# A change to a kernel

A Trainium2 kernel in Tile. Each change is traced through the code before it is run; then its result is given, and at the end why.

## The inputs

From the reference program:

~~~python
D_MODEL = 1024
BATCH = 1
SEQ = 1024
DEPTH = 1
HEAD_DIM = 64
NSA_HEADS = 8
NSA_KV_HEADS = 2
NSA_GROUP = NSA_HEADS // NSA_KV_HEADS
CMP_BLOCK = 32
CMP_STRIDE = 16
CMP_HIDDEN = 256
SLC_BLOCK = 64
N_SELECT = 16
WINDOW = 512
NSA_Q_BLOCK = 64
N_BRANCH = 3
CONV_CHANNELS = 256
CONV_WIDTH = 31
GLA_HEADS = 4
GLA_KEY_DIM = 128
GLA_VALUE_DIM = 256
GLA_GATE_RANK = 16
GLA_TAU = 16.0
GLA_CHUNK = 64
REL_BUCKETS = 32
REL_MAX_DIST = 128
D_FF = -(-8 * D_MODEL // (3 * 256)) * 256
PLE_DIM = 256
EPS = 1e-6
NEG = -1e30
BIG = 1e30
D_MIX = NSA_HEADS * HEAD_DIM + CONV_CHANNELS + GLA_VALUE_DIM
IN_SPLITS = (
    NSA_HEADS * HEAD_DIM,
    NSA_KV_HEADS * HEAD_DIM, NSA_KV_HEADS * HEAD_DIM,
    NSA_KV_HEADS * HEAD_DIM, NSA_KV_HEADS * HEAD_DIM,
    NSA_KV_HEADS * HEAD_DIM, NSA_KV_HEADS * HEAD_DIM,
    NSA_HEADS * N_BRANCH,
    2 * CONV_CHANNELS,
    GLA_KEY_DIM, GLA_KEY_DIM, GLA_VALUE_DIM,
    GLA_GATE_RANK,
    GLA_VALUE_DIM,
)
D_IN = sum(IN_SPLITS)
~~~

The reference program's inputs, by name, type and shape:

~~~text
x: float32 [1, 1024, 1024]
p: float32 [1, 1, 1024, 256]
rel_bias: float32 [32, 8]
mix_norm_g: float32 [1, 1024]
w_in: float32 [1, 1024, 2600]
w_out: float32 [1, 1024, 1024]
cmp_pos_k: float32 [1, 32, 64]
cmp_w1_k: float32 [1, 2048, 256]
cmp_b1_k: float32 [1, 256]
cmp_w2_k: float32 [1, 256, 64]
cmp_pos_v: float32 [1, 32, 64]
cmp_w1_v: float32 [1, 2048, 256]
cmp_b1_v: float32 [1, 256]
cmp_w2_v: float32 [1, 256, 64]
conv_w: float32 [1, 31, 256]
conv_b: float32 [1, 256]
conv_ln_g: float32 [1, 256]
conv_ln_b: float32 [1, 256]
gla_w_alpha: float32 [1, 16, 128]
gla_b_alpha: float32 [1, 128]
gla_norm_g: float32 [1, 256]
ffn_norm_g: float32 [1, 1024]
ffn_w_gate: float32 [1, 1024, 2816]
ffn_w_up: float32 [1, 1024, 2816]
ffn_w_down: float32 [1, 2816, 1024]
ple_norm_g: float32 [1, 1024]
ple_w_gate: float32 [1, 1024, 1024]
ple_w_proj: float32 [1, 256, 1024]
final_norm_g: float32 [1024]
~~~

## The kernel

This version passes the check below. Parts that the changes do not touch are left out, as marked.

~~~python
from contextlib import ExitStack
import numpy as np
import concourse.bass as bass
import concourse.tile as tile
from concourse import mybir
from concourse._compat import with_exitstack
F32 = mybir.dt.float32
F32R = mybir.dt.float32r
I32 = mybir.dt.int32
AF = mybir.ActivationFunctionType
ALU = mybir.AluOpType
AX = mybir.AxisListType
PSUM = bass.MemoryType.PSUM
DRAM = bass.MemoryType.DRAM
S = 1024
D = 1024
P = 128
NT = S // P
KT = D // P
H = 8
HD = 64
FF = 2816
MF = FF // P
EPS = 1e-6
BIG = 1e30
TAPS = 31
NCMP = 63
# ... lines 28 to 31 left out
PAR = {}
_off = 0
for _n, _w in (("mixg", 8), ("ffng", 8), ("pleg", 8), ("convw", 2 * TAPS), ("convb", 2), ("lng", 2), ("lnb", 2),
# ... lines 35 to 38 left out
def _bucket(d):
    n = np.maximum(d, 0)
    nf = np.maximum(n, 1).astype(np.float32)
    large = 16 + (np.log(nf / np.float32(16)) / np.float32(np.log(128 / 16)) * np.float32(16)).astype(np.int32)
    return np.where(n < 16, n, np.minimum(large, 31))
def _constants():
    i = np.arange(P)
    ident = np.eye(P, dtype=np.float32)
    flip = np.ascontiguousarray(ident[:, ::-1])
    same = (i[:, None] // 64) == (i[None, :] // 64)
    up = (same & (i[:, None] <= i[None, :])).astype(np.float32) / 16
    lo = (same & (i[:, None] > i[None, :])).astype(np.float32) / 16
    edge = np.where(i[None, :] <= i[:, None], BIG, 0.0).astype(np.float32)
    t = (np.arange(NT)[None, :] * P + i[:, None])
    end = 16 * np.arange(64) + 31
    cmask = np.where((end[None, None, :] <= t[:, :, None]) & (np.arange(64) < NCMP)[None, None, :], 0.0, BIG)
    rowok = (t >= 31).astype(np.float32)
    cst = np.concatenate([ident, up, lo, rowok], axis=1)
    cst2 = np.concatenate([flip, edge, cmask.reshape(P, 512)], axis=1).astype(np.float32)
    gmask = (same & (i[:, None] <= i[None, :])).astype(np.int32)
    dist = 255 - np.arange(384)
    b = _bucket(dist)
    cm = np.zeros((33, 384), np.float32)
    ok = dist >= 0
    cm[b[ok], np.nonzero(ok)[0]] -= 1.0
    cm[31, ok] += 1.0
    cm[32, ~ok] = BIG
    return cst.astype(np.float32), cst2, gmask, cm
# ... lines 67 to 73 stand in the diff
    mm = nc.tensor.matmul
    const = ctx.enter_context(tc.tile_pool(name="const", bufs=1))
    big = ctx.enter_context(tc.tile_pool(name="big", bufs=NB))
    sm = ctx.enter_context(tc.tile_pool(name="sm", bufs=4))
    psum = ctx.enter_context(tc.tile_pool(name="psum", bufs=1, space=PSUM))
    banks = psum.tile([P, 8, 512], F32, name="banks")
    dram = ctx.enter_context(tc.tile_pool(name="dram", bufs=1, space=DRAM))
    def B(name, dt=F32, shape=(P, 1024)):
        return big.tile(list(shape), dt, name=name, tag="b")
    def SM(name, shape, dt=F32, bufs=4):
        return sm.tile(list(shape), dt, name=name, tag=name, bufs=bufs)
    def M(n, shape, dt=F32):
        return sm.tile(list(shape), dt, name=f"m{n}", tag=f"m{n}", bufs=4 if n == 2 else 6)
    class Ring:
        def __init__(self, lo, hi):
            self.lo, self.hi, self.at = lo, hi, lo
        def __call__(self, n=1):
            if self.at + n > self.hi:
# ... lines 92 to 95 left out
    low, high = Ring(0, 4), Ring(4, 8)
    def f(ap):
        return ap.bitcast(F32)
    def sub(eng, o, i0, i1):
        eng.tensor_tensor(out=o, in0=i0, in1=i1, op=ALU.subtract)
    def pcopy(o, i):
        nc.gpsimd.tensor_scalar(out=o, in0=i, scalar1=1.0, scalar2=0.0, op0=ALU.mult, op1=ALU.add)
    def tap(name, ap):
        if name in dbg:
            nc.sync.dma_start(out=dbg[name], in_=ap)
    cst = const.tile([P, NCST], F32, name="cst")
# ... lines 107 to 111 left out
    pv = {n: par[:, s:e] for n, (s, e) in PAR.items()}
# ... lines 113 to 123 left out
    def rms_rows(x):
        h = B("hrow")
        ss = SM("ss", (P, 1))
        nc.scalar.activation(h, x, AF.Square, accum_out=ss)
        r = rstd_of(ss, D, "r")
        nc.vector.tensor_scalar(out=h, in0=x, scalar1=r, scalar2=None, op0=ALU.mult)
        return h
    def transpose_half(rows, gain, name):
        outs = []
        for kt in range(KT):
            ps = high()
            for j in range(4):
                nc.tensor.transpose(ps[:, j * P:(j + 1) * P], rows[j][:, kt * P:(kt + 1) * P], ident)
            o = B(name, F32R, (P, 2, 512))
            nc.scalar.activation(o[:, 0, :], ps, AF.Copy, scale=gain[:, kt:kt + 1])
            nc.vector.scalar_tensor_tensor(out=o[:, 1, :], in0=ps, scalar=gain[:, kt:kt + 1], in1=f(o[:, 0, :]),
                                           op0=ALU.mult, op1=ALU.subtract)
            outs.append(o)
        return outs
    def load_split(src, width=1024, dve_hi=False):
        nat = B("nat")
        nc.sync.dma_start(out=nat[:, :width], in_=src)
        hi = B("whi", F32R)
        lo_ = B("wlo", F32R)
        if dve_hi:
            nc.vector.tensor_copy(hi[:, :width], nat[:, :width])
        else:
            nc.scalar.copy(hi[:, :width], nat[:, :width])
        sub(nc.vector, lo_[:, :width], nat[:, :width], f(hi[:, :width]))
        return hi, lo_
# ... lines 154 to 158 left out
    def fetch(i):
        if i < len(COL_T) and i not in ready:
            ready[i] = load_split(a["w_t"][i])
    xs = [load_x(t) for t in range(4)]
    hT = [transpose_half([rms_rows(x) for x in xs], pv["mixg"], "hT")]
    fetch(0)
    xs = [load_x(t) for t in range(4, 8)]
    fetch(1)
    hT.append(transpose_half([rms_rows(x) for x in xs], pv["mixg"], "hT"))
    nc.sync.dma_start(out=par[:, 24:], in_=a["par"][:, 24:])
    nc.sync.dma_start(out=cst[:, P:], in_=a["cst"][:, P:])
    gmask = const.tile([P, P], I32, name="gmask")
# ... lines 171 to 181 stand in the diff
                w = slice(kt * P, (kt + 1) * P)
                x = hT[hf][kt]
                mm(o, hi[:, w], x[:, 0, :], start=kt == 0, stop=False)
# ... lines 185 to 197 stand in the diff
        for kt in range(KT):
            x, (wh, wl) = hT[hf][kt], ws[kt]
            mm(ps[:, :n], x[:, 0, c], wh, start=kt == 0, stop=False)
            mm(ps[:, :n], x[:, 0, c], wl, start=False, stop=False)
            mm(ps[:, :n], x[:, 1, c], wh, start=False, stop=kt == KT - 1)
        return ps
    mix = {}
    def mix_tile(kt, hf):
        if (kt, hf) not in mix:
            mix[kt, hf] = B("mix", F32R, (P, 2, 512))
        return mix[kt, hf]
    glu = []
    def glu_tile(c):
        sg = B("sg")
        nc.scalar.activation(sg, mtile(2 * c), AF.Sigmoid)
        h = B("glu")
        nc.vector.tensor_tensor(out=h, in0=mtile(2 * c + 1), in1=sg, op=ALU.mult)
        glu.append(h)
    ycg = dram.tile([4, P, S], F32, name="ycg")
    def conv_taps(c):
        h, w = glu[c], pv["convw"]
        acc = B("acc")
        accs.append(acc)
        nc.vector.tensor_scalar(out=acc, in0=h, scalar1=w[:, c * TAPS + 30:c * TAPS + 31],
                                scalar2=pv["convb"][:, c:c + 1], op0=ALU.mult, op1=ALU.add)
        for j in range(29, -1, -1):
            s = 30 - j
            nc.vector.scalar_tensor_tensor(out=acc[:, s:], in0=h[:, :S - s],
                                           scalar=w[:, c * TAPS + j:c * TAPS + j + 1], in1=acc[:, s:],
                                           op0=ALU.mult, op1=ALU.add)
            yield
    def conv_norm():
        for hf in range(2):
            yn = []
            for j in range(4):
                t = hf * 4 + j
                ps = high()
                for c in range(2):
                    nc.tensor.transpose(ps[:, c * P:(c + 1) * P], accs[c][:, t * P:(t + 1) * P], ident)
                st = SM("bst", (P, 6))
                nc.vector.bn_stats(st, ps[:, :256])
                mv = SM("bmv", (P, 2))
                nc.vector.bn_aggr(mv, st)
                r = rstd_of(mv[:, 1:2], 1, "c")
                nm = SM("nm", (P, 1))
                nc.vector.scalar_tensor_tensor(out=nm, in0=mv[:, 0:1], scalar=-1.0, in1=r, op0=ALU.mult, op1=ALU.mult)
                y = M(1, (P, 256))
                nc.scalar.activation(y, ps[:, :256], AF.Identity, bias=nm, scale=r)
                yn.append(y)
                yield
            for c in range(2):
                ps = high()
                for j in range(4):
                    nc.tensor.transpose(ps[:, j * P:(j + 1) * P], yn[j][:, c * P:(c + 1) * P], ident)
                y = M(2, (P, 512))
                nc.scalar.activation(y, ps, AF.Silu, bias=pv["lnb"][:, c:c + 1], scale=pv["lng"][:, c:c + 1])
                nc.sync.dma_start(out=ycg[c, :, hf * 512:hf * 512 + 512], in_=y)
                yield
    accs = []
    def pump(g, n=1000):
# ... lines 258 to 291 stand in the diff
        for hf in range(2):
            hs = slice(hf * 512, hf * 512 + 512)
            p1 = high()
            for j in range(4):
                nc.tensor.transpose(p1[:17, j * P:(j + 1) * P], ga17[:, hf * 4 + j, :], ident)
            gaT = M(2, (17, 512))
            nc.vector.tensor_copy(gaT, p1[:17, :])
            p2 = high()
# ... lines 300 to 303 left out
        yield
        nc.scalar.activation(ab, ab, AF.Exp, scale=-1.0)
        nc.scalar.activation(ab, ab, AF.Ln, bias=one)
        sub(nc.vector, la, la, ab)
        yield
        ebT, kt, kd = B("ebT"), B("kt"), B("kd")
        for hf in range(2):
            hs = slice(hf * 512, hf * 512 + 512)
            p3 = high()
            for j in range(4):
                mm(p3[:, j * P:(j + 1) * P], la[:, hf * 512 + j * P:hf * 512 + (j + 1) * P], up, start=True, stop=True)
            nc.scalar.activation(ebT[:, hs], p3, AF.Exp)
            p3 = high()
            mm(p3, up, la[:, hs], start=True, stop=True)
            nc.scalar.activation(kt[:, hs], p3, AF.Exp, scale=-1.0)
            p3 = high()
            mm(p3, lo, la[:, hs], start=True, stop=True)
            nc.scalar.activation(kd[:, hs], p3, AF.Exp)
            yield
            gkf = gk_all.rearrange("p t d -> p (t d)")[:, hs]
            nc.vector.tensor_tensor(out=kt[:, hs], in0=kt[:, hs], in1=gkf, op=ALU.mult)
# ... lines 325 to 335 left out
        for t in range(NT):
# ... lines 337 to 365 left out
            for c in range(2):
                n = 2 * t + c
                mm(p7[:, :256], qz[:, c, :], gst[:, n % 3, :], start=c == 0, stop=False)
                if n < 15:
                    for h in range(4):
                        hs, vs = slice(32 * h, 32 * h + 32), slice(64 * h, 64 * h + 64)
                        nc.vector.scalar_tensor_tensor(out=gst[hs, (n + 1) % 3, vs], in0=gst[hs, n % 3, vs],
                                                       scalar=eb[hs, c * 64 + 63:c * 64 + 64],
                                                       in1=p6[c][hs, vs], op0=ALU.mult, op1=ALU.add)
                yield
            for h in range(4):
                vs = slice(64 * h, 64 * h + 64)
                mm(p7[:, vs], aT[:, h * P:(h + 1) * P], gv[:, vs], start=False, stop=h == 3)
            o3 = p7[:, :256].rearrange("p (h d) -> p h d", h=4)
            sq = M(1, (P, 4, 64))
            nc.scalar.activation(sq, o3, AF.Square)
            s4 = SM("gs4", (P, 4))
            nc.vector.tensor_reduce(out=s4, in_=sq, op=ALU.add, axis=AX.X)
            r4 = rstd_of(s4, 64, "g")
            nc.vector.tensor_tensor(out=sq, in0=o3, in1=r4.unsqueeze(2).to_broadcast([P, 4, 64]), op=ALU.mult)
            sqf = sq.rearrange("p h d -> p (h d)")
            nc.gpsimd.tensor_tensor(out=sqf, in0=sqf, in1=grs[t // 4][:, t % 4, :], op=ALU.mult)
            yield
            p8 = high()
            for k in range(2):
                nc.tensor.transpose(p8[:, k * P:(k + 1) * P], sqf[:, k * P:(k + 1) * P], ident)
            if t % 4 == 0:
                yT = SM("yT", (P, 2, 512), bufs=1)
            c0 = (t % 4) * P
            nc.scalar.copy(yT[:, :, c0:c0 + P], p8[:, :256].rearrange("p (k q) -> p k q", k=2))
            if t % 4 == 3:
                hf = t // 4
                for k in range(2):
# ... lines 399 to 405 stand in the diff
        if t % 2 == 0:
            V.append(B("V", F32R, (P, 2, 4, P)))
        v = V[-1][:, t % 2]
        src = ps[:, :256].rearrange("p (g d) -> p g d", d=HD)
# ... lines 410 to 417 stand in the diff
    nc.gpsimd.memset(kc2, 0.0)
    vc2 = [const.tile([P, P], F32R, name=f"vc2_{g}") for g in range(2)]
    for g in range(2):
        nc.gpsimd.memset(f(vc2[g]), 0.0)
    def cmp_ops(which, X):
        ph = [high(), high()]
        for q in range(4):
            w1 = B("w1", F32, (P, 4, 256))
            nc.sync.dma_start(out=w1, in_=a["w1k" if which == 0 else "w1v"][:, q * 1024:(q + 1) * 1024])
# ... lines 427 to 430 left out
            yield
        hid = M(1, (P, 2, 126))
        b1 = pv["b1k" if which == 0 else "b1v"]
        for m in range(2):
            nc.scalar.activation(hid[:, m, :], ph[m][:, :126], AF.Silu, bias=b1[:, m:m + 1])
        w2 = pv["w2k" if which == 0 else "w2v"].rearrange("p (m d) -> p m d", m=2)
        if which == 0:
            pk = high()
            for m in range(2):
                mm(pk[:64, :126], w2[:, m, :], hid[:, m, :], start=m == 0, stop=m == 1)
            src = pk[:64, :126].rearrange("p (g n) -> p g n", g=2)
            nc.scalar.copy(kc2[0:64, :, :NCMP], src)
            nc.scalar.copy(kc2[64:128, :, :NCMP], src)
        else:
            for g in range(2):
                pk = high()
                for m in range(2):
                    mm(pk[:NCMP, :64], hid[:, m, g * NCMP:(g + 1) * NCMP], w2[:, m, :], start=m == 0, stop=m == 1)
                v = vc2[g]
                nc.scalar.copy(v[:NCMP, 0:64], pk[:NCMP, :64])
                sub(nc.vector, v[:NCMP, 64:128], pk[:NCMP, :64], f(v[:NCMP, 0:64]))
                nc.scalar.copy(v[64:64 + NCMP, :], f(v[:NCMP, :]))
        yield
    cmps = []
    for which in range(2):
        ps = mtile(5 + which)
        pos = pv["posk" if which == 0 else "posv"].rearrange("p (u j) -> p u j", u=2)
        X = [B("X", F32, (P, 8, 126)) for _ in range(2)]
        for u in range(2):
            for g in range(2):
                src = ps[g * 64:(g + 1) * 64, :].rearrange("p (n j) -> p j n", j=16)
                for q in range(2):
                    js = slice(q * 8, q * 8 + 8)
                    nc.vector.tensor_tensor(
                        out=X[q][u * 64:(u + 1) * 64, :, g * NCMP:(g + 1) * NCMP],
# ... lines 466 to 471 stand in the diff
        ps = mtile(7 + br)
        k0, k1, kl = B("k0", F32R), B("k1", F32R), B("kl", F32R)
        top, bot = slice(0, 64), slice(64, 128)
        nc.scalar.copy(k0[top], ps[top])
        nc.scalar.copy(k1[bot], ps[bot])
        sub(nc.vector, kl[top], ps[top], f(k0[top]))
        sub(nc.vector, kl[bot], ps[bot], f(k1[bot]))
        nc.scalar.copy(k0[bot], f(k0[top]))
# ... lines 480 to 520 stand in the diff
    for k in range(2):
        nc.gpsimd.memset(tsel[k][:, :768], 0.0)
        nc.gpsimd.memset(twin[k][:, P:384], 0.0)
        pcopy(twin[k][:, :P], edge)
        pcopy(ctab[:, k, :], cmask)
    rag = [B(f"rag{k}", F32R, (P, 2, 3, P)) for k in range(2)]
    for k in range(2):
        nc.gpsimd.memset(f(rag[k][:, :, 1, :]), 0.0)
    def head_setup(h):
        g, r0 = h // 4, 64 * (h % 2)
        src = qf[h // 2][r0:r0 + 64, :]
        qs = B("qst", F32R)
        gh, gl = slice(g * 64, g * 64 + 64), slice((1 - g) * 64, (1 - g) * 64 + 64)
        rr = slice(r0, r0 + 64)
        heads[h] = [qs, None]
        for k in range(2):
            ks = slice(k * 512, k * 512 + 512)
            pcopy(qs[rr, ks], src[:, ks])
            if r0 == g * 64:
                sub(nc.gpsimd, qs[gl, ks], src[:, ks], f(qs[rr, ks]))
            else:
                pcopy(qs[gh, ks], f(qs[rr, ks]))
                sub(nc.gpsimd, qs[rr, ks], src[:, ks], f(qs[rr, ks]))
        b = h % 2
        nc.sync.dma_start(out=tsel[b][:, 768:], in_=nd[h])
        nc.sync.dma_start(out=twin[b][:, 384:640], in_=nd[h])
        nr = tsel[b][:, 768:]
        ct = ctab[:, b, :]
        band = nr[:, 31:256:16]
        pcopy(ct[:, 0:7], band[:, 8:15])
        for qb in range(1, NT):
            o = qb * 64 + 8 * qb - 8
            pcopy(ct[:, o:o + 15], band)
# ... lines 554 to 559 left out
        mn = SM("cmn", (P, NT), bufs=2)
        nc.vector.tensor_reduce(out=mn, in_=sc, op=ALU.min, axis=AX.X)
        nc.gpsimd.tensor_tensor(out=sc, in0=sc, in1=mn.unsqueeze(2).to_broadcast([P, NT, 64]), op=ALU.subtract)
        nc.scalar.activation(sc, sc, AF.Exp, scale=-1.0)
# ... lines 564 to 566 left out
        nc.vector.tensor_tensor(out=cs, in0=cs, in1=gcmp[:, :, h], op=ALU.mult)
        nc.gpsimd.tensor_tensor(out=sc, in0=sc, in1=cs.unsqueeze(2).to_broadcast([P, NT, 64]), op=ALU.mult)
        yield
        pcT = B("pcT", F32R)
        heads[h][1] = pcT
        for hf in range(2):
            ps = tr()
            for j in range(4):
                nc.tensor.transpose(ps[:64, j * P:(j + 1) * P], sc[:, hf * 4 + j, :], ident)
            o = slice(hf * 512, hf * 512 + 512)
            nc.scalar.copy(pcT[0:64, o], ps[:64])
            sub(nc.vector, pcT[64:128, o], ps[:64], f(pcT[0:64, o]))
    def scores(h, qs, qb, ps_out):
        g, b = h // 4, h % 2
        q = qs[:, qb * P:(qb + 1) * P]
        gh = slice(g * 64, g * 64 + 64)
        sums = SM("sums", (P, 2), bufs=6)
        p = None
        for br in range(2):
            kb0 = 0 if br == 0 else max(0, qb - 4)
# ... lines 587 to 591 left out
            while c < off + n:
                e = min(off + n, (c // 512 + 1) * 512)
                segs.append((c, max(e, c + 256)))
                c = e
            for c, e in segs:
                k = slice(kb0 * P + c - off, kb0 * P + e - off)
                mm(ps[:, c:e], q, kdup[br][g][:, k], start=True, stop=False)
                mm(ps[:, c:e], q[gh], klow[br][gh, k], start=False, stop=True)
# ... lines 600 to 613 stand in the diff
        nc.vector.reciprocal(sums, sums)
        for br in range(2):
            kb0 = 0 if br == 0 else max(0, qb - 4)
            n = (qb + 1 - kb0) * P
            nc.gpsimd.tensor_scalar(out=ps_out[br][:, :n], in0=ps_out[br][:, :n], scalar1=sums[:, br:br + 1],
                                    scalar2=gates[:, qb, 3 * h + 1 + br:3 * h + 2 + br], op0=ALU.mult, op1=ALU.mult)
        yield
    def unit_scores(h, j, qs, pp):
        for e in range(2):
# ... lines 623 to 631 stand in the diff
            both = list(range(ka[1], 2 * j + 1))
            edge_kb = ka[0] if ka[0] < ka[1] else None
            batches.append((br, ka, edge_kb, [2 * j + 1]))
            batches += [(br, ka, None, both[i:i + 2]) for i in range(0, len(both), 2)]
        def blk(e, kb, br, ka):
            return pp[e][br][:, (kb - ka[e]) * P:(kb - ka[e] + 1) * P]
        def transposes(br, ka, edge_kb, kbs):
            work = []
            ps = tr()
            if kbs[0] == 2 * j + 1:
                rt = rag[ragn[0] % 2]
                ragn[0] += 1
                if edge_kb is not None:
                    nc.tensor.transpose(ps[:, 0:P], blk(0, edge_kb, br, ka), ident)
                nc.tensor.transpose(ps[:, 2 * P:3 * P], blk(1, kbs[0], br, ka), ident)
                vv = ps[:, :3 * P].rearrange("p (s q) -> p s q", q=P)
                sl = slice(0, 3, 2) if edge_kb is not None else slice(2, 3)
                nc.scalar.copy(rt[:, 0, sl, :], vv[:, sl, :])
                sub(nc.vector, rt[:, 1, sl, :], vv[:, sl, :], f(rt[:, 0, sl, :]))
                if edge_kb is not None:
                    work.append((br, edge_kb, rt[:, 0, 0:2, :], rt[:, 1, 0:2, :]))
                work.append((br, kbs[0], rt[:, 0, 1:3, :], rt[:, 1, 1:3, :]))
            else:
                for m, kb in enumerate(kbs):
                    for e in range(2):
                        nc.tensor.transpose(ps[:, (2 * m + e) * P:(2 * m + e + 1) * P], blk(e, kb, br, ka), ident)
                w = 256 * len(kbs)
                pt = B("pt", F32R, (P, 2, 512))
                nc.scalar.copy(pt[:, 0, :w], ps[:, :w])
                sub(nc.vector, pt[:, 1, :w], ps[:, :w], f(pt[:, 0, :w]))
# ... lines 662 to 699 stand in the diff
            if ib >= nb or (ia < na and ia * nb <= ib * na):
                next(ga, None)
                ia += 1
            else:
                next(gb, None)
# ... lines 705 to 713 stand in the diff
            h, j = units[u]
            if j == 0:
                nxt = head_setup(h + 1) if h + 1 < H else iter(())
# ... lines 717 to 781 stand in the diff
        for n in range(2):
            ns = slice(n * 512, n * 512 + 512)
            ps = high()
            for i in range(2):
                m, (wh, wl) = acts[i][hf], wd[i]
                mm(ps, m[:, 0, c], wh[:, ns], start=i == 0, stop=False)
# ... lines 788 to 810 stand in the diff
    h3 = []
    tp3, ppr = Ring(6, 8), Ring(4, 6)
    def prep(t):
        hr = rms_rows(x1[t])
        th, tl = B("h3h", F32R), B("h3l", F32R)
        for k in range(2):
            ps = tp3()
            for j in range(4):
                nc.tensor.transpose(ps[:, j * P:(j + 1) * P], hr[:, (4 * k + j) * P:(4 * k + j + 1) * P], ident)
            o = slice(k * 512, k * 512 + 512)
            nc.scalar.copy(th[:, o], ps)
# ... lines 822 to 828 stand in the diff
    for t in range(NT):
        c = slice(t * P, (t + 1) * P)
        th, tl = h3[t]
        pn, ph_, pl_ = M(1, (P, 256)), M(1, (P, 256), F32R), M(1, (P, 256), F32R)
        nc.sync.dma_start(out=pn, in_=a["pT"][t])
        nc.scalar.copy(ph_, pn)
        sub(nc.vector, pl_, pn, f(ph_))
        pp_ = ppr(2)
        for n in range(2):
            ns = slice(n * 512, n * 512 + 512)
            for k in range(2):
                ks, (wh, wl) = slice(k * P, (k + 1) * P), wp[k]
                mm(pp_[:, ns], ph_[:, ks], wh[:, ns], start=k == 0, stop=False)
                mm(pp_[:, ns], ph_[:, ks], wl[:, ns], start=False, stop=False)
                mm(pp_[:, ns], pl_[:, ks], wh[:, ns], start=False, stop=k == 1)
        pg = low(2)
        for n in range(2):
            ns = slice(n * 512, n * 512 + 512)
            for kt in range(KT):
                ks = slice(kt * P, (kt + 1) * P)
                wh, wl = wg[kt]
# ... lines 850 to 866 stand in the diff
    def tiles(w):
        k, n = w.shape
        return w.reshape(k // P, P, n // P, P).transpose(2, 1, 0, 3).reshape(n // P, P, k)
    def rows(w):
        k, n = w.shape
        return w.reshape(k // P, P, n).transpose(1, 0, 2).reshape(P, k // P * n)
# ... lines 873 to 881 left out
    w2 = lambda w: rows(w)
    par = {
        "mixg": cols(v["mix_norm_g"][0]), "ffng": cols(v["ffn_norm_g"][0]), "pleg": cols(v["ple_norm_g"][0]),
# ... lines 885 to 891 left out
    cst, cst2, gmask, cm = _constants()
    return {
        "x": v["x"][0], "pT": v["p"][0, 0].reshape(NT, P, 2, P).transpose(0, 3, 2, 1).reshape(NT, P, 256), "rel_bias": v["rel_bias"],
        "w_t": cat([tiles(w_in[:, c:c + P]) for c in COL_T], axis=0),
        "w_a": rows(pick(COL_A)), "w_b": rows(pick(COL_B)), "w_v": rows(pick(COL_V)),
        "w_out": v["w_out"][0], "w1k": w1(v["cmp_w1_k"][0]), "w1v": w1(v["cmp_w1_v"][0]),
        "wal": cat([v["gla_w_alpha"][0], v["gla_b_alpha"]], axis=0),
        "w_g": tiles(v["ffn_w_gate"][0]), "w_u": tiles(v["ffn_w_up"][0]), "w_d": v["ffn_w_down"][0],
# ... lines 900 to 922 left out
~~~

## The check

Each version is built for the chip and then run in the instruction-level simulator with its race detector on. The run must end, and the outputs must be finite and agree with the reference within bounds. A version can fail by a data race, a semaphore race, a deadlock, NaN or inf, wrong values, a read of memory that it has not written, or a refusal by the build. The simulator fills memory that was never written with NaN and refuses most reads of bytes that still belong to an earlier tile. Tile gives a tile its slot at its first write; tiles of one tag take their slots in the order in which the code first writes them, while other ready work may be reordered; a deadlock over slots is found when the kernel is built. The race detector takes semaphore waits and drains, with what follows from them, as order. Queue order serves between TensorE's matmuls and transposes, except in the row-tile case below; on another engine it does not order a compute instruction's write after an earlier compute instruction's read, whatever the distance. It also counts as data races, when nothing orders them, two engines on one PSUM bank and 32-partition quadrant, reads included; two matmuls from different row tiles of one tiling mode into one bank and quadrant; and two Pool instructions in which different Q7 cores both read or both write the same 16 partitions, the cores being counted from each operand's start partition. A wait on an engine's compute instruction covers its earlier compute instructions. Most reads of SBUF or PSUM bytes last written under another tensor's name are refused, padding included.

## Change 1, to the kernel above

~~~diff
--- before.py
+++ after.py
@@ -67,7 +67,8 @@
 NCST = 3 * P + NT
 NB = 43
 RINGS = ((0, 4), (4, 7), (7, 8))
-LOOK = 2
+LOOK = 4
+DEPTH = 2
 @with_exitstack
 def tile_block(ctx: ExitStack, tc: tile.TileContext, a: dict, out: bass.AP, dbg: dict):
     nc = tc.nc
@@ -171,11 +172,11 @@
     nc.sync.dma_start(out=gmask, in_=a["gmask"])
     wal = const.tile([17, P], F32, name="wal")
     nc.sync.dma_start(out=wal, in_=a["wal"])
-    def mtile(i):
+    def mtile(i, ring=low):
         fetch(i)
         fetch(i + 1)
         hi, lo_ = ready.pop(i)
-        ps = low(2)
+        ps = ring(2)
         for hf in range(2):
             o = ps[:, hf * 512:(hf + 1) * 512]
             for kt in range(KT):
@@ -185,13 +186,12 @@
                 mm(o, hi[:, w], x[:, 1, :], start=False, stop=False)
                 mm(o, lo_[:, w], x[:, 0, :], start=False, stop=kt == KT - 1)
         return ps
-    def row_weights(src, n, per):
-        ws = []
+    def row_loads(ws, src, n, per):
         for k in range(0, KT, per):
             m = min(per, KT - k)
             hi, lo_ = load_split(src[:, k * n:(k + m) * n], m * n)
             ws += [(hi[:, q * n:(q + 1) * n], lo_[:, q * n:(q + 1) * n]) for q in range(m)]
-        return ws
+            yield
     def row_tile(ws, n, t):
         ps = low()
         hf, c = t // 4, slice((t % 4) * P, (t % 4 + 1) * P)
@@ -258,34 +258,42 @@
         for _ in range(n):
             if next(g, g) is g:
                 break
+    wA, wB, wV = [], [], []
+    loadA, loadB = row_loads(wA, a["w_a"], 384, 2), row_loads(wB, a["w_b"], 272, 3)
+    loadV = row_loads(wV, a["w_v"], 280, 3)
     glu_tile(0)
     taps = conv_taps(0)
     pump(taps, 6)
     glu_tile(1)
-    pump(taps, 12)
+    pump(loadA, 2)
+    pump(taps, 8)
     gqT = B("gqT")
     nc.scalar.activation(gqT, mtile(4), AF.Copy, scale=32.0 ** -0.5)
-    pump(taps, 12)
-    wA = row_weights(a["w_a"], 384, 2)
-    wB = row_weights(a["w_b"], 272, 3)
-    pump(taps)
+    pump(loadA)
+    pump(taps, 4)
     gk_all = B("gk", F32, (P, NT, P))
     gvs = [B("gv", F32, (P, 4, 256)) for _ in range(2)]
     grs = [B("grs", F32, (P, 4, 256)) for _ in range(2)]
     ga17 = SM("ga17", (P, NT, 17), bufs=1)
     nc.gpsimd.memset(ga17, 1.0)
-    taps = conv_taps(1)
     for t in range(NT):
         pa = row_tile(wA, 384, t)
         nc.scalar.copy(gk_all[:, t, :], pa[:, :P])
         nc.scalar.copy(gvs[t // 4][:, t % 4, :], pa[:, P:384])
+        if t >= 4:
+            pump(loadB, 1)
+        pump(taps, 3)
+    pump(taps)
+    taps = conv_taps(1)
+    for t in range(NT):
         pb = row_tile(wB, 272, t)
         nc.vector.tensor_copy(ga17[:, t, :16], pb[:, :16])
         gr = grs[t // 4][:, t % 4, :]
         nc.scalar.activation(gr, pb[:, 16:272], AF.Silu)
         nc.gpsimd.tensor_tensor(out=gr, in0=gr, in1=pv["gng"], op=ALU.mult)
-        pump(taps, 4)
-    pump(taps)
+        if t >= 4:
+            pump(loadV, 1)
+        pump(taps, 3)
     norm = conv_norm()
     def gla_ops():
         ab, la = B("ab"), B("la")
@@ -399,7 +407,32 @@
                     nc.sync.dma_start(out=ycg[2 + k, :, hf * 512:hf * 512 + 512], in_=yT[:, k, :])
             yield
     gla = gla_ops()
-    wV = row_weights(a["w_v"], 280, 3)
+    rb = const.tile([33, H], F32, name="rb")
+    nc.gpsimd.memset(rb, 1.0)
+    nc.sync.dma_start(out=rb[:32, :], in_=a["rel_bias"])
+    cm = B("cm")[:33, :384]
+    nc.sync.dma_start(out=cm, in_=a["cm"])
+    cst2 = B("cst2")
+    nc.sync.dma_start(out=cst2[:, :768], in_=a["cst2"])
+    flip, edge, cmask = cst2[:, :P], cst2[:, P:2 * P], cst2[:, 2 * P:768]
+    pu = high()
+    mm(pu[:H, :384], rb, cm, start=True, stop=True)
+    u = B("uvec")[:H, :384]
+    nc.vector.tensor_copy(u, pu[:H, :384])
+    ud = dram.tile([H, 384], F32, name="ud")
+    nc.sync.dma_start(out=ud, in_=u)
+    nd = dram.tile([H, P, 256], F32, name="nd")
+    for k in range(2):
+        nf = B("nf", F32, (P, 4, 256))
+        nc.sync.dma_start(out=nf, in_=bass.AP(tensor=ud.tensor, offset=ud.offset + k * 4 * 384,
+                                              ap=[[1, P], [384, 4], [1, 256]]))
+        nr = B("near", F32, (P, 4, 256))
+        for m in range(2):
+            ps = high()
+            mm(ps, flip, nf[:, 2 * m:2 * m + 2, :], start=True, stop=True)
+            nc.vector.tensor_copy(nr[:, 2 * m:2 * m + 2, :], ps)
+        nc.sync.dma_start(out=nd[4 * k:4 * k + 4].rearrange("h p j -> p h j"), in_=nr)
+    pump(loadV)
     V = []
     for t in range(NT):
         ps = row_tile(wV, 280, t)
@@ -410,8 +443,9 @@
         nc.scalar.copy(v[:, :, 0:HD], src)
         sub(nc.vector, v[:, :, HD:P], src, f(v[:, :, 0:HD]))
         nc.scalar.activation(gates[:, t, :], ps[:, 256:280], AF.Sigmoid)
-        pump(norm, 2)
-        pump(gla, 2)
+        pump(taps, 3)
+        pump(norm, 2 if t > 3 else 0)
+        pump(gla, 1)
     nc.vector.tensor_tensor(out=gcmp, in0=gates.rearrange("p t (h b) -> p t h b", b=3)[:, :, :, 0],
                             in1=rowok.unsqueeze(2).to_broadcast([P, NT, H]), op=ALU.mult)
     kc2 = const.tile([P, 2, 64], F32, name="kc2")
@@ -466,6 +500,7 @@
                         in0=src[:, js, u:u + NCMP],
                         in1=pos[g * 64:(g + 1) * 64, u, js].unsqueeze(2).to_broadcast([64, 8, NCMP]), op=ALU.add)
         cmps.append(cmp_ops(which, X))
+        pump(taps, 10)
         pump(gla, 9)
     kdup, klow = [], []
     for br in range(2):
@@ -480,41 +515,9 @@
         nc.scalar.copy(k1[top], f(k1[bot]))
         kdup.append((k0, k1))
         klow.append(kl)
+        pump(norm)
         pump(gla, 9)
-    qf = []
-    for i in range(4):
-        q = B("qf")
-        nc.scalar.activation(q, mtile(9 + i), AF.Copy, scale=-0.125)
-        qf.append(q)
-        pump(gla, 9)
-        if i < 2:
-            pump(cmps[i])
-    pump(gla)
-    rb = const.tile([33, H], F32, name="rb")
-    nc.gpsimd.memset(rb, 1.0)
-    nc.sync.dma_start(out=rb[:32, :], in_=a["rel_bias"])
-    cm = B("cm")[:33, :384]
-    nc.sync.dma_start(out=cm, in_=a["cm"])
-    cst2 = B("cst2")
-    nc.sync.dma_start(out=cst2[:, :768], in_=a["cst2"])
-    flip, edge, cmask = cst2[:, :P], cst2[:, P:2 * P], cst2[:, 2 * P:768]
-    pu = high()
-    mm(pu[:H, :384], rb, cm, start=True, stop=True)
-    u = B("uvec")[:H, :384]
-    nc.vector.tensor_copy(u, pu[:H, :384])
-    ud = dram.tile([H, 384], F32, name="ud")
-    nc.sync.dma_start(out=ud, in_=u)
-    nd = dram.tile([H, P, 256], F32, name="nd")
-    for k in range(2):
-        nf = B("nf", F32, (P, 4, 256))
-        nc.sync.dma_start(out=nf, in_=bass.AP(tensor=ud.tensor, offset=ud.offset + k * 4 * 384,
-                                              ap=[[1, P], [384, 4], [1, 256]]))
-        nr = B("near", F32, (P, 4, 256))
-        for m in range(2):
-            ps = high()
-            mm(ps, flip, nf[:, 2 * m:2 * m + 2, :], start=True, stop=True)
-            nc.vector.tensor_copy(nr[:, 2 * m:2 * m + 2, :], ps)
-        nc.sync.dma_start(out=nd[4 * k:4 * k + 4].rearrange("h p j -> p h j"), in_=nr)
+        pump(cmps[br])
     tsel = [B(f"tsel{k}") for k in range(2)]
     twin = [B(f"twin{k}") for k in range(2)]
     ctab = B("ctab", F32, (P, 2, 512))
@@ -600,14 +603,14 @@
             s = ps[:, off:off + n]
             tb = twin[b][:, :640] if n == 640 and br == 1 else tsel[b][:, 1024 - n:]
             mn = SM("mn", (P, 1), bufs=6)
-            nc.vector.tensor_tensor_reduce(out=s, in0=s, in1=tb, scale=1.0, scalar=3e38, op0=ALU.add, op1=ALU.min,
-                                           accum_out=mn)
             if br == 0 or n > 512:
                 p, at = B("p"), 0
             else:
                 at = n
             p_ = p[:, at:at + n]
-            nc.scalar.activation(p_, s, AF.Exp, bias=mn, scale=-1.0, accum_out=sums[:, br:br + 1])
+            nc.vector.tensor_tensor_reduce(out=p_, in0=s, in1=tb, scale=1.0, scalar=3e38, op0=ALU.add, op1=ALU.min,
+                                           accum_out=mn)
+            nc.scalar.activation(p_, p_, AF.Exp, bias=mn, scale=-1.0, accum_out=sums[:, br:br + 1])
             ps_out.append(p_)
             if br == 0:
                 yield
@@ -623,9 +626,8 @@
             pp.append([])
             yield from scores(h, qs, 2 * j + e, pp[e])
     ragn = [0]
-    def unit_values(h, j, pp, po, last):
+    def values(h, j, pp):
         g = h // 4
-        o = po[:, (j % 2) * 256:(j % 2) * 256 + 256]
         batches = []
         for br in range(2):
             ka = [0 if br == 0 else max(0, 2 * j + e - 4) for e in range(2)]
@@ -662,38 +664,39 @@
                 for m, kb in enumerate(kbs):
                     work.append((br, kb, pt[:, 0, m * 256:(m + 1) * 256], pt[:, 1, m * 256:(m + 1) * 256]))
             return work
-        ahead = None
-        for n, bt in enumerate(batches + [None]):
-            nxt_ = transposes(*bt) if bt is not None else None
-            if ahead is not None:
-                for m, (br, kb, hi, lo_) in enumerate(ahead):
-                    v = V[kb // 2][:, kb % 2, br * 2 + g, :]
-                    mm(o, v, hi, start=False, stop=False)
-                    mm(o, v, lo_, start=False, stop=last and bt is None and m == len(ahead) - 1)
-            ahead = nxt_
-            yield
+        for n, bt in enumerate(batches):
+            work = transposes(*bt)
+            fifo.append((h, j, n, n == len(batches) - 1, work))
+            if len(fifo) > DEPTH:
+                products(*fifo.pop(0))
+            yield
+    def finish(h, hf, po):
+        r0 = 64 * (h % 2)
+        rr = slice(r0, r0 + 64)
+        o = M(2, (P, 512))
+        nc.scalar.copy(o[rr], po[0:64])
+        nc.vector.tensor_tensor(out=o[rr], in0=po[64:128], in1=o[rr], op=ALU.add)
+        m = mix_tile(h // 2, hf)
+        pcopy(m[rr, 0, :], o[rr])
+        sub(nc.gpsimd, m[rr, 1, :], o[rr], f(m[rr, 0, :]))
+    fifo = []
+    def products(h, j, n, last, work):
+        nonlocal po
+        g = h // 4
+        if j % 2 == 0 and n == 0:
+            po = acc_o()
+            mm(po, vc2[g], heads[h][1][:, (j // 2) * 512:(j // 2) * 512 + 512], start=True, stop=False)
+        o = po[:, (j % 2) * 256:(j % 2) * 256 + 256]
+        for m, (br, kb, hi, lo_) in enumerate(work):
+            v = V[kb // 2][:, kb % 2, br * 2 + g, :]
+            mm(o, v, hi, start=False, stop=False)
+            mm(o, v, lo_, start=False, stop=last and j % 2 == 1 and m == len(work) - 1)
+        if last and j % 2 == 1:
+            finish(h, j // 2, po)
     big_s, tr, acc_o = Ring(*RINGS[0]), Ring(*RINGS[1]), Ring(*RINGS[2])
     heads = {}
     units = [(h, j) for h in range(H) for j in range(4)]
     po = None
-    def finish(h, hf, po):
-        r0 = 64 * (h % 2)
-        rr = slice(r0, r0 + 64)
-        t1 = M(2, (P, 512))
-        nc.scalar.copy(t1[0:64], po[64:128])
-        o = M(2, (P, 512))
-        nc.vector.tensor_tensor(out=o[rr], in0=po[0:64], in1=t1[0:64], op=ALU.add)
-        m = mix_tile(h // 2, hf)
-        pcopy(m[rr, 0, :], o[rr])
-        sub(nc.gpsimd, m[rr, 1, :], o[rr], f(m[rr, 0, :]))
-    def values(h, j, pp):
-        nonlocal po
-        if j % 2 == 0:
-            po = acc_o()
-            mm(po, vc2[h // 4], heads[h][1][:, (j // 2) * 512:(j // 2) * 512 + 512], start=True, stop=False)
-        yield from unit_values(h, j, pp, po, j % 2 == 1)
-        if j % 2 == 1:
-            finish(h, j // 2, po)
     def weave(ga, na, gb, nb):
         ia = ib = 0
         while ia < na or ib < nb:
@@ -705,9 +708,56 @@
                 ib += 1
         pump(ga)
         pump(gb)
+    qf = []
+    def query(i):
+        q = B("qf")
+        nc.scalar.activation(q, mtile(9 + i, high if i else low), AF.Copy, scale=-0.125)
+        qf.append(q)
+    query(0)
+    pump(gla)
     pump(head_setup(0))
+    wo, nats = {}, {}
+    def mix_load(kt):
+        if kt >= 4:
+            nats[kt] = B("nat")
+            nc.sync.dma_start(out=nats[kt], in_=ycg[kt - 4])
+    def mix_split(kt, hf):
+        if kt >= 4:
+            m, n = mix_tile(kt, hf), nats[kt][:, hf * 512:hf * 512 + 512]
+            nc.scalar.copy(m[:, 0, :], n)
+            sub(nc.vector, m[:, 1, :], n, f(m[:, 0, :]))
+    def out_group(ts, ps):
+        hf = ts[0] // 4
+        for k, kt in enumerate((4, 5, 6, 7, 0, 1, 2, 3)):
+            if kt not in wo:
+                mix_load(kt)
+                wo[kt] = load_split(a["w_out"][kt * P:(kt + 1) * P, :])
+            if ts[0] % 4 == 0:
+                mix_split(kt, hf)
+            m, (wh, wl) = mix[kt, hf], wo[kt]
+            for t in ts:
+                c = slice((t % 4) * P, (t % 4 + 1) * P)
+                for n in range(2):
+                    ns = slice(n * 512, n * 512 + 512)
+                    o = ps[:, (t - ts[0]) * 1024 + n * 512:(t - ts[0]) * 1024 + (n + 1) * 512]
+                    mm(o, m[:, 0, c], wh[:, ns], start=k == 0, stop=False)
+                    mm(o, m[:, 0, c], wl[:, ns], start=False, stop=False)
+                    mm(o, m[:, 1, c], wh[:, ns], start=False, stop=k == KT - 1)
+            yield
+    x1, h2T = [], []
+    def out_rows(ts, ps):
+        rows = []
+        for t in ts:
+            x = B("x1")
+            nc.sync.dma_start(out=x, in_=a["x"][t * P:(t + 1) * P, :])
+            nc.vector.tensor_tensor(out=x, in0=ps[:, (t - ts[0]) * 1024:(t - ts[0] + 1) * 1024], in1=x, op=ALU.add)
+            tap(f"x1_{t}", x)
+            x1.append(x)
+            rows.append(rms_rows(x))
+        return rows
     nxt = iter(())
     pend = []
+    ps = None
     for u in range(len(units) + LOOK):
         ga = gb = iter(())
         if u < len(units):
@@ -717,65 +767,68 @@
             pp = []
             ga = unit_scores(h, j, heads[h][0], pp)
             pend.append((h, j, pp))
+        elif ps is None:
+            ps = low(4)
+            og = out_group((0, 1), ps)
         nb = 0
         if u >= LOOK:
             h_, j_, pp_ = pend.pop(0)
             gb = values(h_, j_, pp_)
             nb = 2 + (2 * j_ + 2) // 2 + (min(2 * j_ + 1, 4) + 1) // 2
         weave(ga, 4, gb, nb)
+        if 0 < u < 4:
+            query(u)
         if u < len(units) and j < 3:
             pump(nxt, 1)
-    for kt in range(4, KT):
-        nat = B("nat")
-        nc.sync.dma_start(out=nat, in_=ycg[kt - 4])
-        for hf in range(2):
-            m, n = mix_tile(kt, hf), nat[:, hf * 512:hf * 512 + 512]
-            nc.scalar.copy(m[:, 0, :], n)
-            sub(nc.vector, m[:, 1, :], n, f(m[:, 0, :]))
-    for kt in range(KT):
+        if u >= len(units):
+            pump(og, 1)
+    while fifo:
+        products(*fifo.pop(0))
+    for kt in range(4):
         tap(f"mix{kt}", f(mix[kt, 0]))
-    wo = [load_split(a["w_out"][kt * P:(kt + 1) * P, :]) for kt in range(KT)]
-    x1, h2T = [], []
-    rows = []
-    for t in range(NT):
-        x = B("x1")
-        nc.sync.dma_start(out=x, in_=a["x"][t * P:(t + 1) * P, :])
-        ps = low(2)
-        hf, c = t // 4, slice((t % 4) * P, (t % 4 + 1) * P)
-        for kt in range(KT):
-            m, (wh, wl) = mix[kt, hf], wo[kt]
-            for n in range(2):
-                ns = slice(n * 512, n * 512 + 512)
-                mm(ps[:, ns], m[:, 0, c], wh[:, ns], start=kt == 0, stop=False)
-                mm(ps[:, ns], m[:, 0, c], wl[:, ns], start=False, stop=False)
-                mm(ps[:, ns], m[:, 1, c], wh[:, ns], start=False, stop=kt == KT - 1)
-        nc.vector.tensor_tensor(out=x, in0=ps, in1=x, op=ALU.add)
-        tap(f"x1_{t}", x)
-        x1.append(x)
-        rows.append(rms_rows(x))
-        if t % 4 == 3:
-            h2T.append(transpose_half(rows, pv["ffng"], "h2T"))
-            rows = []
+    pump(og)
+    rows = out_rows((0, 1), ps)
+    ps = high(4)
+    pump(out_group((2, 3), ps))
+    rows += out_rows((2, 3), ps)
+    ps = low(4)
+    pump(out_group((4, 5), ps))
+    rows2 = out_rows((4, 5), ps)
+    h2T.append(transpose_half(rows, pv["ffng"], "h2T"))
+    ps = low(4)
+    pump(out_group((6, 7), ps))
+    rows2 += out_rows((6, 7), ps)
+    gu = {}
+    def fetch_gu(m, n):
+        if m < MF and (m, n) not in gu:
+            gu[m, n] = load_split(a["w_u" if n else "w_g"][m])
     def gate_up(m):
-        gh, gl = load_split(a["w_g"][m])
-        uh, ul = load_split(a["w_u"][m])
-        acts = []
-        for hf in range(2):
-            ps = low(2)
-            for n, (wh, wl) in enumerate(((gh, gl), (uh, ul))):
-                o = ps[:, n * 512:(n + 1) * 512]
-                for kt in range(KT):
-                    w, x = slice(kt * P, (kt + 1) * P), h2T[hf][kt]
-                    mm(o, wh[:, w], x[:, 0, :], start=kt == 0, stop=False)
-                    mm(o, wh[:, w], x[:, 1, :], start=False, stop=False)
-                    mm(o, wl[:, w], x[:, 0, :], start=False, stop=kt == KT - 1)
-            sg = M(2, (P, 512))
-            nc.scalar.activation(sg, ps[:, :512], AF.Silu)
-            nc.vector.tensor_tensor(out=sg, in0=ps[:, 512:], in1=sg, op=ALU.mult)
-            act = B("act", F32R, (P, 2, 512))
-            pcopy(act[:, 0, :], sg)
-            sub(nc.gpsimd, act[:, 1, :], sg, f(act[:, 0, :]))
-            acts.append(act)
+        sgs, acts = {}, {}
+        order = ((0, 0), (1, 0), (0, 1), (1, 1)) if m == 0 else ((0, 0), (0, 1), (1, 0), (1, 1))
+        for k, (n, hf) in enumerate(order):
+            if m == 0 and k == 2:
+                h2T.append(transpose_half(rows2, pv["ffng"], "h2T"))
+            fetch_gu(m, n)
+            wh, wl = gu[m, n]
+            ps = (high if m == 0 and hf == 0 else low)()
+            for kt in range(KT):
+                w, x = slice(kt * P, (kt + 1) * P), h2T[hf][kt]
+                mm(ps, wh[:, w], x[:, 0, :], start=kt == 0, stop=False)
+                mm(ps, wh[:, w], x[:, 1, :], start=False, stop=False)
+                mm(ps, wl[:, w], x[:, 0, :], start=False, stop=kt == KT - 1)
+            if n == 0:
+                sgs[hf] = sg = M(2, (P, 512))
+                nc.scalar.activation(sg, ps, AF.Silu)
+                if hf == 0:
+                    fetch_gu(m, 1)
+            else:
+                sg = sgs[hf]
+                nc.vector.tensor_tensor(out=sg, in0=ps, in1=sg, op=ALU.mult)
+                acts[hf] = act = B("act", F32R, (P, 2, 512))
+                pcopy(act[:, 0, :], sg)
+                sub(nc.gpsimd, act[:, 1, :], sg, f(act[:, 0, :]))
+                if hf == 0 and m > 0 or hf == 1 and m == 0:
+                    fetch_gu(m + 1, 0)
         return acts
     def down(acts, wd, t):
         hf, c = t // 4, slice((t % 4) * P, (t % 4 + 1) * P)
@@ -788,23 +841,32 @@
                 mm(ps, m[:, 0, c], wl[:, ns], start=False, stop=False)
                 mm(ps, m[:, 1, c], wh[:, ns], start=False, stop=i == 1)
             nc.vector.tensor_tensor(out=x1[t][:, ns], in0=ps, in1=x1[t][:, ns], op=ALU.add)
+    def w_down(ch):
+        return [load_split(a["w_d"][(2 * ch + i) * P:(2 * ch + i + 1) * P, :]) for i in range(2)]
     prev = None
     for ch in range(MF // 2):
-        acts = [gate_up(2 * ch + i) for i in range(2)]
-        wd = [load_split(a["w_d"][(2 * ch + i) * P:(2 * ch + i + 1) * P, :]) for i in range(2)]
-        if prev is not None:
+        acts = [gate_up(2 * ch)]
+        wd = w_down(ch - 1) if ch > 0 else None
+        acts.append(gate_up(2 * ch + 1))
+        if 0 < ch < MF // 2 - 1:
             for t in range(NT):
-                down(*prev, t)
-        prev = (acts, wd)
+                down(prev, wd, t)
+        if ch < MF // 2 - 1:
+            prev = acts
     wg = []
-    for kt in range(KT):
+    def gate_weights(kt):
         nat = B("nat")
         nc.sync.dma_start(out=nat, in_=a["w_pg"][kt * P:(kt + 1) * P, :])
         hi, lo_ = B("whi", F32R), B("wlo", F32R)
         gk_ = pv["pleg"][:, kt:kt + 1]
         nc.scalar.activation(hi, nat, AF.Copy, scale=gk_)
-        nc.vector.scalar_tensor_tensor(out=lo_, in0=nat, scalar=gk_, in1=f(hi), op0=ALU.mult, op1=ALU.subtract)
+        nc.gpsimd.tensor_scalar(out=nat, in0=nat, scalar1=gk_, scalar2=0.0, op0=ALU.mult, op1=ALU.add)
+        sub(nc.gpsimd, lo_, nat, f(hi))
         wg.append((hi, lo_))
+    wd2 = w_down(MF // 2 - 1)
+    for t in range(NT):
+        gate_weights(t)
+        down(prev, wd, t)
     wp = [load_split(a["w_pp"][k * P:(k + 1) * P, :]) for k in range(2)]
     fg = B("fg")
     nc.sync.dma_start(out=fg, in_=a["fg"])
@@ -822,7 +884,7 @@
             sub(nc.vector, tl[:, o], ps, f(th[:, o]))
         h3.append((th, tl))
     for t in range(NT):
-        down(*prev, t)
+        down(acts, wd2, t)
         tap(f"x2_{t}", x1[t])
         if t < 2:
             prep(t)
@@ -850,17 +912,22 @@
                 mm(pg[:, ns], th[:, ks], wh[:, ns], start=kt == 0, stop=False)
                 mm(pg[:, ns], th[:, ks], wl[:, ns], start=False, stop=False)
                 mm(pg[:, ns], tl[:, ks], wh[:, ns], start=False, stop=kt == KT - 1)
-        sg = B("psg")
-        nc.scalar.activation(sg, pg, AF.Sigmoid)
-        nc.vector.tensor_tensor(out=sg, in0=pp_, in1=sg, op=ALU.mult)
-        x = x1[t]
-        nc.vector.tensor_tensor(out=x, in0=x, in1=sg, op=ALU.add)
+        sg, x = B("psg"), x1[t]
+        ss2 = SM("ss2", (P, 2))
+        for n in range(2):
+            ns = slice(n * 512, n * 512 + 512)
+            nc.scalar.activation(sg[:, ns], pg[:, ns], AF.Sigmoid)
+            nc.vector.tensor_tensor(out=sg[:, ns], in0=pp_[:, ns], in1=sg[:, ns], op=ALU.mult)
+            nc.vector.tensor_tensor(out=x[:, ns], in0=x[:, ns], in1=sg[:, ns], op=ALU.add)
+            nc.scalar.activation(sg[:, ns], x[:, ns], AF.Square, accum_out=ss2[:, n:n + 1])
         ss = SM("ss", (P, 1))
-        nc.scalar.activation(sg, x, AF.Square, accum_out=ss)
+        nc.vector.tensor_tensor(out=ss, in0=ss2[:, 0:1], in1=ss2[:, 1:2], op=ALU.add)
         r = rstd_of(ss, D, "r")
         y = B("y")
-        nc.vector.scalar_tensor_tensor(out=y, in0=x, scalar=r, in1=fg, op0=ALU.mult, op1=ALU.mult)
-        nc.sync.dma_start(out=out[c, :], in_=y)
+        for n in range(2):
+            ns = slice(n * 512, n * 512 + 512)
+            nc.vector.scalar_tensor_tensor(out=y[:, ns], in0=x[:, ns], scalar=r, in1=fg[:, ns], op0=ALU.mult, op1=ALU.mult)
+            nc.sync.dma_start(out=out[c, ns], in_=y[:, ns])
         if t + 2 < NT:
             prep(t + 2)
 def _layout(v):
~~~

### Trace

1. The diff, hunk by hunk.
 - `LOOK` goes from 2 to 4 and `DEPTH = 2` is new. `NB = 43` is unchanged, so tag "b" keeps 43 slots of 4 KiB.
 - `mtile` takes a ring. `row_loads` becomes a generator of `load_split` calls (tags "b").
 - The conv, `row_tile` and `gla` pumping is re-spread. `rb`, `cm`, `cst2`, `u`, `nf` and `near` move earlier.
 - `query(0)` precedes `head_setup(0)`. `query(1..3)` run inside the unit loop, in banks 4-7.
 - `scores` writes the biased scores to `p_` in SBUF, then takes Exp in place.
 - `values` puts work into `fifo`, `products` drains it, and `finish` uses one temporary.
 - The output projection becomes `out_group`, partly inside the loop's tail. The FFN fetches are split, and `down` for chunk 9 is moved.
 - The tail is done in halves with `ss2`.

2. `finish`: `nc.scalar.copy(o[rr], po[0:64])`, then `in0=po[64:128], in1=o[rr]`. For even h the PSUM input starts at partition 64 and the SBUF input at 0. Is that legal? The Trainium skill's VectorE page puts the refusal on start partitions of SBUF inputs, and only one input is in SBUF here. The PSUM page allows at most one PSUM tensor input, and there is one. Legal.

3. `rag` has two tiles, while products lag by two batches. Could a rag tile be rewritten before its products are issued? For j = 0 the batches are R, [0], R, [0], so rag n+2 comes at least four batches after rag n. Batch k's products are issued when batch k+2 is appended. The rewrite at k+4 comes later in code. Closed by `if len(fifo) > DEPTH`.

4. `po`: `products` binds it by `nonlocal`, and the enclosing function assigns `po = None`. At j even and n == 0, `mm(po, ..., start=True)` covers the whole bank 7, and later products use `start=False`. The previous `finish` is issued before the next `acc_o()`. The order of code is sound.

5. `scores`: `out=p_` with `in0=s` in PSUM and `tb` in SBUF, then `nc.scalar.activation(p_, p_, ...)`. For qb < 4, br 1 starts at `at = n` in the same tile, and 2n ≤ 1024. In bounds.

6. Slots of tag "b" over the unit loop. Which tiles are alive when it starts? `hT` holds 2 × 8 = 16, since `query(1..3)` still read all of them through `x = hT[hf][kt]`. `V` holds 4 (`if t % 2 == 0`). `k0`, `k1`, `kl` for two branches make 6. `tsel` 2, `twin` 2, `ctab` 1 and `rag` 2 make 7. The sum is 33. In the old code all queries came before `tsel`, so `hT` was gone by then.

7. Head 0 adds `qst` and `pcT`: 35. `qf[0]` makes 36, and `query(0)` fetched 9 and 10, so the two tiles of `ready[10]` are held: 38.

8. u = 0: qb 0 and 1 write one `p` each, 40. `pump(nxt, 1)` writes head 1's `qst`, 41. `qf[0]` serves heads 0 and 1 only, so it can likely go early: 40.

9. u = 1: qb 2 and 3 have n = 384 and 512, one `p` each: 42. `query(1)` fetches 11, needing `nat`, `whi`, `wlo`. Does it stop here? The matmuls of `mtile(10)` need only tiles already written, so they can run ahead and free two: 40 + 3 = 43. It just fits. `nat` goes, then `qf[1]` comes: 43. The matmuls of `mtile(11)` can likewise run early and free the two tiles of weight 11: 41. Any scratch tile in the omitted part of `head_setup` could only make this tighter; the count does not rest on it.

10. u = 2: qb 4 and 5 have n = 640 on both branches, so `if br == 0 or n > 512` gives each branch its own tile, four in all. Two fit, reaching 43. The third `p` needs a slot that something must release.

11. What could release one?
 - `hT`: its last reads are the matmuls of `mtile(12)` in `query(3)`. Their weights are first written by `fetch(12)`, called by `mtile(11)` in `query(2)`, after `weave` of u = 2. In tag order those tiles follow all four `p` tiles, so `hT` cannot go first.
 - `p` of u = 0 and 1: read by `transposes` at u = 4 and 5 into banks 4-6. `query(2)` and `query(3)`, in pairs from `Ring(4, 8)`, take all of banks 4-7 before that in code. Both are evacuated into `qf` tiles later in tag order (`qf[2]`, `qf[3]`). The transposes cannot be moved ahead of them.
 - `qst` of both heads, `pcT`, `qf[1]`, `V`, the K tiles, `tsel`, `twin`, `ctab` and `rag` all have readers at later units that depend on later tiles.
 
12. Check the total without any weight tile: 33 + `pcT` 1 + `qst` 2 + `qf[1]` 1 + `p` 8 = 45 against `NB = 43`. Reordering ready work has already been granted, including early matmuls that free weights. The shortage is two slots, on every schedule.

13. Remaining places. The conv pumps: `taps` of channel 1 get 24 + 24 steps, enough for 30, and `pump(norm, 2 if t > 3 else 0)` starts at t = 4, after 8 × 3 + 5 × 3 = 39 steps, so `accs` has both full. `ss2` columns are each written by `accum_out` before the add. `wd` for `prev` in the last loop is `w_down(MF // 2 - 2)`, matching chunk 9; `wd2` matches `acts` of chunk 10. No fault met there.

14. Weighing: values, banks and operands hold in the places traced. The slot shortage at the third `p` of u = 2 is met when the kernel is built, ahead of any simulated fault. The write of `p` waits for `hT` or old `p` tiles, and these wait for weights 12 and `qf[2]`, which stand behind that same write in the tag. The forecast is a deadlock over slots of tag "b".

Verdict before the run: it deadlocks (chance of passing: 6 in 100).

### Result

The version deadlocked.

~~~text
DeadlockException: Deadlock detected!
Tile m1_10733 (needed by I-10736, InstTensorTensor from kernel.py::101) is waiting for a slot of tag 'm1' (without tag= or offset=, a tile's tag is its name) of pool 'sm' (bufs=6); all of that tag's slots are held by m1_10518, m1_10519, m1_10625, m1_10626, m1_10731, m1_10732.
Tile p_2528 (needed by I-2529, InstCustomDveAnt from kernel.py::611) is waiting for a slot of tag 'b' of pool 'big' (bufs=43); all of that tag's slots are held by V_1159, V_1249, V_1318, V_1436, ctab_2169, hT_120, hT_127, hT_134, hT_141, hT_148, hT_155, hT_162, hT_169, hT_224, hT_231, hT_238, hT_245, hT_252, hT_259, hT_266, hT_273, k0_1833, k0_2049, k1_1834, k1_2050, kl_1835, kl_2051, p_2354, p_2369, p_2401, p_2416, p_2508, p_2516, pcT_2337, qf_2427, qst_2303, qst_2380, rag0_2178, rag1_2179, tsel0_2165, tsel1_2166, twin0_2167, twin1_2168.
If the tiles on a line above must be live at the same time, raise bufs= for their tag or give some of them another tag.
  line 987, in kernel: nc, arrays = build(inputs)
  line 982, in build: with tile.TileContext(nc, schedule_with_timeline_sim=True) as tc:
~~~

## Trying a fix

Steps 10 to 12 already found it: p_2528 is the third `p` of u = 2. The second line's 43 holders include all 16 hT tiles and six `p`, while weight 12 comes later in tag "b". The m1 line is likely only the stalled tail. Weight 12 must precede these `p` tiles.

~~~diff
--- before.py
+++ after.py
@@ -776,7 +776,8 @@
             gb = values(h_, j_, pp_)
             nb = 2 + (2 * j_ + 2) // 2 + (min(2 * j_ + 1, 4) + 1) // 2
+        if u < 2:
+            for i in range(2 * u + 1, min(2 * u + 3, 4)):
+                query(i)
         weave(ga, 4, gb, nb)
-        if 0 < u < 4:
-            query(u)
         if u < len(units) and j < 3:
             pump(nxt, 1)
~~~

Queries 1 and 2 now precede the scores of u = 0, and query 3 those of u = 1. In code order the count reaches 42 after two `p` and 43 with head 1's `qst`, then `hT` goes. The risk is a later shortage that this one hid: with four units pending, u = 15 counts 43, and the h2T transposes before rows 6 and 7 also count 43. Both fit with no slot to spare, so passing is likely. Chance of passing: 79 in 100.

The patched version passed the check.

The run confirms that the slots of tag "b" now suffice and that no second fault was hidden; the patched version was not run on a chip. It does not confirm the forecast's counts of 43. The patch cures the fault. It gives up part of the spread: queries 1 and 2 stand together before the scores of u = 0, and none follows u = 1. "Weight 12 must precede these `p` tiles" is too strong: more slots, given space, would also do.

## Why change 1 failed

The rule stated with the check decides: tiles of one tag are first written in the order of the code, so weight 12 cannot pass a `p` tile that waits ahead of it, and ready work behind it may run early only if the tiles of this tag that it uses are already written. Before the change, all four queries stood before `tsel` and the unit loop, so `hT` had had its last reads before any `p` asked for a slot.

On a chip. The build stops while the instructions are being ordered, so no program exists and nothing reaches a chip.

The trace in hindsight. Two details are false, and neither changes a count. Step 7 says that `query(0)` fetched 9 and 10, but `mtile(8)` had already called `fetch(9)`, so only weight 10 was loaded there. Step 10 gives n = 640 on both branches for qb 4 and 5, but for qb 5 branch 0 has n = 768; four `p` tiles are asked for all the same.

Steps 6 to 12 decided it. The list of holders has no weight tile, which bears out step 9: the matmuls of weights 10 and 11 do run early. Step 11's claim that `query(2)` and `query(3)` take all of banks 4-7 rests on left-out lines of `Ring`. The omitted part of `head_setup` held no tag "b" slot when the build stopped.

The trace named no second fault, and the patched version passed without one. It did not foresee the `m1` line, likely a consequence, since that line went without an edit to tag `m1`.

To carry over. When a change moves the last readers of a large group of tiles past new allocations of the same tag, count the live tiles at each later first write, in code order. Where the count passes the slots, check that whatever must free a slot needs no tile that is first written later in that tag than the tile that waits.
